# A change to a kernel

A Trainium2 kernel in raw Bass. Each change is traced through the code before it is run; then its result is given, and at the end why.

## The inputs

From the reference program:

~~~python
D_MODEL = 1024
BATCH = 1
SEQ = 512
DEPTH = 1
CHUNK = 64
Q_BLOCK = 128
SB_HEADS = 8
SB_HD = 64
SB_DIM = SB_HEADS * SB_HD
ML_HEADS = 4
ML_HD = 128
ML_DIM = ML_HEADS * ML_HD
CONV_W = 4
MEM_LEN = 256
MEM_HEADS = 4
MEM_HD = 128
MEM_DIM = MEM_HEADS * MEM_HD
N_BRANCH = 3
N_KEYS = 128
N_EXPERTS = N_KEYS * N_KEYS
PEER_HEADS = 8
PEER_QDIM = 256
PEER_HALF = PEER_QDIM // 2
PEER_TOPK = 16
PEER_BLOCK = 128
EPS = 1e-6
IN_COLS = 3 * SB_DIM + 3 * ML_DIM + 2 * ML_HEADS + ML_DIM + MEM_DIM + N_BRANCH * D_MODEL
kernel_name = "hybrid_stickbreak_mlstm_memxattn_peer"
_drawn_inputs = setup_inputs
def setup_inputs(seed: int = 0) -> dict:
    key = jax.random.key(seed)
    ks = jax.random.split(key, 26)
    def nrm(k, shape, scale):
        return jax.random.normal(k, shape, jnp.float32) * scale
    L = DEPTH
    return {
        "x": nrm(ks[0], (BATCH, SEQ, D_MODEL), 1.0),
        "mem": nrm(ks[1], (BATCH, MEM_LEN, D_MODEL), 1.0),
        "g_mix": 1.0 + nrm(ks[2], (L, D_MODEL), 0.1),
        "w_in": nrm(ks[3], (L, D_MODEL, IN_COLS), D_MODEL ** -0.5),
        "b_igate": nrm(ks[4], (L, ML_HEADS), 0.1),
        "b_fgate": 3.0 + nrm(ks[5], (L, ML_HEADS), 0.5),
        "conv_w": nrm(ks[6], (L, CONV_W, 2 * ML_DIM), 0.5),
        "conv_b": nrm(ks[7], (L, 2 * ML_DIM), 0.02),
        "ml_norm_g": 1.0 + nrm(ks[8], (L, ML_HD), 0.1),
        "mem_norm_g": 1.0 + nrm(ks[9], (L, D_MODEL), 0.1),
        "w_mem_kv": nrm(ks[10], (L, D_MODEL, 2 * MEM_DIM), D_MODEL ** -0.5),
        "q_norm_g": 1.0 + nrm(ks[11], (L, MEM_HD), 0.1),
        "k_norm_g": 1.0 + nrm(ks[12], (L, MEM_HD), 0.1),
        "w_sb_o": nrm(ks[13], (L, SB_DIM, D_MODEL), SB_DIM ** -0.5),
        "w_ml_o": nrm(ks[14], (L, ML_DIM, D_MODEL), ML_DIM ** -0.5),
        "w_mem_o": nrm(ks[15], (L, MEM_DIM, D_MODEL), MEM_DIM ** -0.5),
        "b_gate": nrm(ks[16], (L, N_BRANCH * D_MODEL), 0.1),
        "w_out": nrm(ks[17], (L, D_MODEL, D_MODEL), D_MODEL ** -0.5),
        "g_ffn": 1.0 + nrm(ks[18], (L, D_MODEL), 0.1),
        "w_peer_q": nrm(ks[19], (L, D_MODEL, PEER_HEADS * PEER_QDIM), D_MODEL ** -0.5),
        "peer_k1": nrm(ks[20], (L, PEER_HEADS, N_KEYS, PEER_HALF), PEER_HALF ** -0.5),
        "peer_k2": nrm(ks[21], (L, PEER_HEADS, N_KEYS, PEER_HALF), PEER_HALF ** -0.5),
        "peer_u": nrm(ks[22], (L, N_EXPERTS, D_MODEL), D_MODEL ** -0.5),
        "peer_v": nrm(ks[23], (L, N_EXPERTS, D_MODEL), 0.5),
    }
def setup_inputs(seed=0):
    import zlib
    import numpy as np
    out = dict(_drawn_inputs(seed))
    spreads = {}
    factors = {'b_igate': 64.0, 'conv_b': 3.348, 'q_norm_g': 3.16, 'k_norm_g': 3.259}
    for name, (base, spread) in spreads.items():
        noise = np.random.default_rng([zlib.crc32(name.encode()), seed]).standard_normal(out[name].shape)
        drawn = base * np.exp(spread * noise) if base else spread * noise
        out[name] = __import__('jax').numpy.asarray(drawn.astype(out[name].dtype))
    for name, factor in factors.items():
        out[name] = (out[name] * factor).astype(out[name].dtype)
    return out
~~~

## The kernel

This version passes the check below. Parts that the changes do not touch are left out, as marked.

~~~python
from contextlib import ExitStack
import concourse.bass as bass
import numpy as np
from concourse import mybir
F32 = mybir.dt.float32
F32R = mybir.dt.float32r
BF16 = mybir.dt.bfloat16
U32 = mybir.dt.uint32
ALU = mybir.AluOpType
ACT = mybir.ActivationFunctionType
AX = mybir.AxisListType
P = 128
T = 512
TT = T // P
D = 1024
KD = D // P
MEM = 256
MT = MEM // P
SBH, SBD = 8, 64
MLH = 4
NH = 4
HD = 128
BANK = 512
CAUSAL_AT = [0, 512, 1024, 896]
# ... lines 25 to 29 left out
NKEYS = 128
NEG = -3.0e38
GT = 8
PAIR = 2
# ... lines 34 to 40 stand in the diff
N_GATE = N_TOP + PER_BLOCK * (NBLK // 4)
PAIRS = SBH // 2
MASKED = -1.0e30
EARLY = (N_GATE + 8, N_GATE + 12, N_GATE + 16)
SPREAD = 128.0
KEEP = 1.0 - 1.0 / SPREAD
I_T, I_IF, I_N, I_KV, I_G, I_BR, I_OUT, I_PQ = 0, 16, 17, 33, 41, 65, 77, 85
# ... lines 48 to 54 left out
DVE_LOW = (0, I_IF + 1) + tuple(I_KV + d for d in (1, 2, 4, 5, 7, 8, 10, 11)) + (I_PQ - 1,)
# ... lines 56 to 58 left out
def weights_of(n):
    if n in KV_AT:
        n = I_KV + KV_AT.index(n)
    elif I_KV <= n < I_G + GATES_IN_KV:
# ... lines 63 to 68 stand in the diff
    if isinstance(value, int) and value <= 0:
        return
    eng.wait_ge(sem, value)
def build(nc, A, out, gates_dram, pre_dram, acts_dram):
    ctx = ExitStack()
    with ctx:
        def sb(name, cols, dt=F32, rows=P):
            return ctx.enter_context(nc.sbuf_tensor(name, [rows, cols], dt))
        def sem(name):
            return ctx.enter_context(nc.semaphore(name))
        ident = sb("ident", P)
# ... lines 80 to 82 left out
        eps_col = sb("eps_col", 1)
        cols = sb("cols", NCOLS)
        qg_scaled = sb("qg_scaled", 1)
        bif = sb("bif", 2, rows=4)
        sums = sb("sums", 64)
        roots = sb("roots", 64)
        rstd = sb("rstd", 64)
# ... lines 90 to 93 left out
        def carve(name, at, size, dt=F32):
            assert at + size <= STORE, (name, at + size)
            with ExitStack() as held:
                if at:
                    held.enter_context(nc.sbuf_tensor("before_" + name, [P, at], F32))
                place[name] = held.enter_context(nc.sbuf_tensor(name, [P, size], dt))
            return place[name][:, :]
# ... lines 101 to 126 left out
        rstd_b = carve("rstd_b", 51344, T)
# ... lines 128 to 141 left out
        gate_s = carve("gate_s", 45072, 4096)
        merged_r = carve_r("merged_r", 30720, 8192)
        h_res = carve("h_res", 0, 4096)
        hT_r = carve_r("hT_r", 38912, 8192)
# ... lines 146 to 152 stand in the diff
        u_raw = [carve(f"uraw{s}", at, 1024) for s, at in enumerate((12288, 13312, 22528, 23552))]
        u_pairs = [carve_r(f"u_r{s}", at, 2048) for s, at in enumerate((24576, 10240, 18432, 20480))]
        act_stage = carve("act_stage", 8192, 2048)
        qryT = carve("qryT", 26624, 2048)
# ... lines 157 to 166 left out
        onehots = [carve(f"onehots{i}", at, n * 512) for i, (at, n) in enumerate(((27648, 13), (47104, 6), (14336, 6)))]
# ... lines 168 to 182 left out
        h3 = h_res.rearrange("p (t d) -> p t d", d=D)
# ... lines 184 to 214 left out
        r_abs, r_f, r_lf, r_b, r_a, r_max, r_m, r_zero = (row(n) for n in range(8))
        r_all3 = r_all.rearrange("p (h t) -> p h t", t=T)
        S_X, S_Q, S_K, S_ML, S_H = 0, 6, 22, 30, 46
# ... lines 218 to 236 left out
        vr = vraw.rearrange("p (s c) -> p s c", c=D)
# ... lines 238 to 249 left out
        iota3 = iota_exp.bitcast(BF16).rearrange("p (k t) -> p k t", t=PAIR)
        ps = ctx.enter_context(nc.psum_tensor("ps", [P, 8 * BANK], F32))
        def bank(b, n=1):
            return ps[:, b * BANK:(b + n) * BANK]
# ... lines 254 to 260 stand in the diff
        mem_in = sem("mem_in")
        squared, rooted, scaled = sem("squared"), sem("rooted"), sem("scaled")
        turned, xT_hi, xT_out, memT_hi, memT_out = (
            sem("turned"), sem("xT_hi"), sem("xT_out"), sem("memT_hi"), sem("memT_out"))
        act_step, dve_step = sem("act_step"), sem("dve_step")
        w_in = [sem(f"w_in{s}") for s in range(4)]
# ... lines 267 to 273 stand in the diff
        pre_back = [sem(f"pre_back{s}") for s in range(4)]
        y_hi, y_lo, m_hi, m_lo = sem("y_hi"), sem("y_lo"), sem("m_hi"), sem("m_lo")
        if_ln = sem("if_ln")
        rows_made, thr_made, cols_turned, cols_out = sem("rows_made"), sem("thr_made"), sem("cols_turned"), sem("cols_out")
# ... lines 278 to 292 left out
        h_rooted, h_widened, hn_made, hT_done, hT_hi, hT_out = (
            sem("h_rooted"), sem("h_widened"), sem("hn_made"), sem("hT_done"), sem("hT_hi"), sem("hT_out"))
# ... lines 295 to 324 left out
        def _(pool):
            pool.memset(ident[:, :], 0.0).then_inc(const_set, 1)
            pool.memset(neg_tri[:, :], -1.0).then_inc(const_set, 1)
            pool.memset(neg_ones[:, :], -1.0).then_inc(const_set, 1)
            pool.memset(eps_col[:, :], EPS).then_inc(const_set, 1)
# ... lines 330 to 373 left out
            for i, done in ((0, if_low), (32, w_lo_ready)):
                pool.tensor_tensor(hi_k[:, :, 64 + i:64 + i + MLH], raw_k[:, :, i:i + MLH],
                                   hi_k[:, :, i:i + MLH].bitcast(F32), ALU.subtract).then_inc(done, 1)
# ... lines 377 to 383 left out
            low_ws(I_G + 18, I_PQ - 1 - I_G - 18)
            low_ws(I_PQ, ITEMS - I_PQ)
# ... lines 386 to 393 left out
        def _(sp):
            def load_x(i):
                sp.dma_start(xs3[:, i, :], A["x"][i * P:(i + 1) * P, :]).then_inc(x_in[i], 16)
            def load_item(n, s, skip=0, made_by_dve=1):
                wait_low_w(sp, n - 4, made_by_dve)
                w = weights_of(n) if isinstance(n, int) else n + skip
# ... lines 400 to 409 stand in the diff
                load_item(s, s)
            sp.dma_start(mems3, A["mem"].rearrange("(t p) d -> p t d", p=P)).then_inc(mem_in, 16)
            sp.dma_start(wf_raw.rearrange("p (k c) -> p k c", c=MLH),
                         A["w"][I_IF + 1].rearrange("p (k c) -> p k c", c=P)[:, :, 0:MLH]).then_inc(if_in, 16)
            sp.wait_ge(w_pool, 2)
            for n in range(4, 6):
                load_item(n, n % 4)
            sp.wait_ge(rstd_made, 1)
            sp.dma_start(acts_dram[1, 0, :].rearrange("(p t) -> p t", p=P), rstd[:, 0:TT]).then_inc(row_out, 16)
            sp.wait_ge(row_out, 16)
            sp.dma_start(rstd_p, acts_dram[1, 0, :].partition_broadcast(P)).then_inc(row_in, 16)
            for n in range(6, 8):
                load_item(n, n % 4)
            with sp.Fori(2, I_IF // 4) as i:
                for s in range(4):
                    load_item(i * 4 + s, s)
# ... lines 426 to 431 left out
            sp.dma_start(acts_dram[0, 0:4, :], r_max).then_inc(row_out, 16)
            loaded = I_KV - 1
            for m in range(24):
# ... lines 435 to 437 left out
                if m == 1:
                    sp.wait_ge(row_out, 32)
                    sp.dma_start(r_all, acts_dram[0, 0:4, :].rearrange("h t -> (h t)").partition_broadcast(P)
                                 ).then_inc(row_in, 16)
# ... lines 442 to 452 left out
            sp.dma_start(xa3, A["x"].rearrange("(t p) d -> p t d", p=P)).then_inc(xa_in, 16)
            for p in range(4, 12):
                load_item(I_BR + p, (I_BR + p) % 4)
                load_pre(p)
            def load_items(first, last, made_by_dve):
                with sp.Fori((first - I_OUT) // 4, (last - I_OUT) // 4) as i:
                    for s in range(4):
                        load_item(i * 4 + (I_OUT + s), (I_OUT + s) % 4, 1, made_by_dve)
            load_items(I_OUT, I_PQ, MIX_LOW)
            for n in range(I_PQ, I_PQ + 4):
# ... lines 463 to 475 stand in the diff
                    wait_low_u(sp, n - 4)
                sp.dma_start(u_raw[s], A["u"][n]).then_inc(u_in[s], 16)
            def load_v(n, s):
                at_least(sp, v_lo, n - 3)
                sp.dma_start(vr[:, s, :], A["v"][n]).then_inc(v_in[s], 16)
# ... lines 481 to 488 left out
            def load_act(n, s):
                at_least(sp, w_full, n - 3)
                sp.dma_start(ai3[:, s, :], acts_dram[n]).then_inc(act_back[s], 16)
            sp.wait_ge(item_done, I_OUT)
            for n in range(2):
                load_u(n, n)
            sp.wait_ge(hT_done, KD)
            for n in range(2, 4):
                load_u(n, n)
            def spill(n, s):
                sp.wait_ge(gelu_done, n + 1)
                sp.dma_start(acts_dram[n], as3[:, s, :]).then_inc(act_stored[s], 16)
# ... lines 501 to 551 left out
            for t in range(TT - 1):
                sp.wait_ge(flushed, t + 1)
                sp.dma_start(out[t * P:(t + 1) * P, :], h3[:, t, :]).then_inc(stored, 16)
            for h in range(2):
                c_ = slice(h * BANK, (h + 1) * BANK)
                sp.wait_ge(flushed, TT + h)
                sp.dma_start(out[(TT - 1) * P:TT * P, c_], h3[:, TT - 1, c_]).then_inc(stored, 16)
            sp.wait_ge(stored, 16 * (TT + 1))
        @block.tensor
        def _(pe):
            def turn(dst, src, rows_=P):
                return pe.transpose(dst, src, ident[0:rows_, 0:rows_])
            def take_item(n, made_by_dve=1):
                wait_low_w(pe, n, made_by_dve)
            def first_item(n, act, high, low, turn_last):
# ... lines 567 to 587 left out
                ins.then_inc(item_done, 1)
            def t_item(n, s, b, act, made_by_dve=1):
                take_item(n, made_by_dve)
                for k in range(KD):
                    for ww, wa in PARTS:
                        ins = pe.matmul(bank(b), wr4[:, s, ww, k * P:(k + 1) * P], act[:, wa, k, :],
                                        start=k == 0 and ww + wa == 0, stop=k == KD - 1 and ww == 1)
                ins.then_inc(item_done, 1)
            def n_item(n, s, j, b0, act, tiles, landed=None):
                take_item(n)
                for k in range(2):
                    if landed is not None:
                        pe.wait_ge(landed, (2 * j + k) // 2 + 1)
                    for t in range(tiles):
                        for ww, wa in PARTS:
                            ins = pe.matmul(bank(b0 + t), act[:, wa, 2 * j + k, t * P:(t + 1) * P],
                                            wr4[:, s, ww, k * BANK:(k + 1) * BANK],
                                            start=j == 0 and k == 0 and ww + wa == 0,
                                            stop=j == 3 and k == 1 and ww == 1, skip_group_check=True)
# ... lines 607 to 616 stand in the diff
                    ins.then_inc(turned, 1)
            def last_x():
# ... lines 619 to 626 stand in the diff
            first_item(0, xr4, xT_hi, xT_out, last_x)
            for n in range(1, 4):
                t_item(n, n % 2, n, xr4)
            pe.wait_ge(scaled, MT)
            for k in range(KD):
                for i in range(MT):
                    ins = turn(bank(4 + k // 2)[:, (k % 2 * MT + i) * P:(k % 2 * MT + i + 1) * P],
# ... lines 634 to 642 left out
            for k in range(KD):
# ... lines 644 to 646 left out
            ins.then_inc(item_done, 1)
            for b in range(4):
                if b == 0:
                    pe.wait_ge(memT_out, KD)
# ... lines 651 to 674 left out
            def turn_rows():
                pe.wait_ge(thr_made, 1)
                pe.wait_ge(y_out, PAIRS - 1)
                for i, r in enumerate((r_a, r_m)):
                    for t in range(TT):
                        at = (i * TT + t) * 4
                        ins = turn(bank(6)[:, at:at + 4], r[:, t * P:(t + 1) * P], 4)
                ins.then_inc(cols_turned, 1)
            def causal(s, kt, q0=None):
                q0 = kt if q0 is None else q0
                at = s * 3 * BANK + CAUSAL_AT[kt] + (q0 - kt) * P
# ... lines 686 to 743 left out
            def ml_values(h):
                pe.wait_ge(w_ready, h + 1)
                for t in range(TT):
                    at = (h % 2 * 3 + t // 2) * BANK + (t % 2) * (HD + 1)
# ... lines 748 to 759 left out
            pe.wait_ge(num_out, MLH)
# ... lines 761 to 771 left out
            def mem_scores(h):
                at_least(pe, mexp_ready, h - 1)
                for t in range(TT):
                    at = (h % 2) * 2 * BANK + t * MEM
# ... lines 776 to 808 left out
            def branch(b):
                pe.wait_ge(y_lo, b + 1)
                for i in range(4):
                    n, b0 = I_BR + i, 2 * i
                    take_item(b * 4 + n, MIX_LOW)
                    if isinstance(b, int) and b == 0:
                        pe.wait_ge(*((mlT_out, 2), (mlT_out, MLH), (mpT_out, NH), (my_out, NH))[i])
                    else:
                        pe.wait_ge(br_used, b * 8 + (2 * i - 6))
                    for e in range(2):
                        for k in range(4):
                            for ww, wa in PARTS:
                                at = (wa * 4 + k) * T
# ... lines 822 to 824 left out
                    ins.then_inc(item_done, 1)
# ... lines 826 to 834 left out
            def turn_second(t):
                pe.wait_ge(h_out, TT + t + 1)
                for k in range(4, KD):
                    turn_block(t, k)
            for b in range(2):
                pe.wait_ge(br_used, 20 + 4 * b)
                for j in range(4):
# ... lines 842 to 844 left out
                    if n == I_OUT + 4:
                        pe.wait_ge(h_out, TT)
# ... lines 847 to 864 left out
            out_part(2, 3).then_inc(item_done, 1)
# ... lines 866 to 869 left out
            out_part(3, 3).then_inc(item_done, 1)
# ... lines 871 to 873 left out
            pe.wait_ge(w_hi_ready, I_PQ)
# ... lines 875 to 890 left out
            ins.then_inc(item_done, 1)
# ... lines 892 to 897 left out
                                    start=True, stop=True)
                ins.then_inc(score_done, 1)
            for n in range(4):
                if n:
# ... lines 902 to 907 stand in the diff
                pe.wait_ge(pq_out, n - 3)
                t_item(I_PQ + n, (I_PQ + n) % 2, n % 4, hr4)
                for g in SCORES_AFTER.get(n, ()):
                    key_scores(g, g % 4)
            key_scores(15, 3)
            def turn_lists(t):
                pe.wait_ge(list_ready, t + 1)
                at_least(pe, list_out, t)
                for n in range(3):
                    ins = turn(bank(2)[:, n * P:(n + 1) * P], lists[t % 2].out[:, n, :])
# ... lines 918 to 943 left out
            pe.wait_ge(x2_made, KD)
# ... lines 945 to 948 left out
            def gate_group(g, s):
                pe.wait_ge(oh_ready, g + 1)
                at_least(pe, gate_out, g if s % 4 == 0 else g - 2)
                for q in range(GT):
                    for w in range(2):
                        at = (2 + 2 * (s % 4 % 3)) * BANK + q * P
# ... lines 955 to 996 left out
        def _(act):
            steps = [0]
            def link(ins):
                steps[0] += 1
                ins.then_inc(act_step, 1)
                act.wait_ge(act_step, steps[0])
# ... lines 1003 to 1008 left out
            for dst, src in ((tri_r, neg_tri[:, :]), (ones_r, neg_ones[:, :]), (ident_bf, ident[:, :]), (mask_bf, mask)):
                act.activation(dst, src, ACT.Copy).then_inc(sb_consts, 1)
# ... lines 1011 to 1015 left out
            def mem_norm():
# ... lines 1017 to 1019 left out
                act.activation(roots[:, TT:S_Q], sums[:, TT:S_Q], ACT.Sqrt, bias=eps_col[:, :],
                               scale=1.0 / D).then_inc(rooted, 1)
            def high_w(n, q):
                act.wait_ge(w_in[q], (n // 4 + 1) * 16 if isinstance(n, int) else n * 4 + (16 - 4 * q))
                at_least(act, item_done, n - 1)
                act.activation(wr4[:, q % 2, 0, :], raw3[:, q, :], ACT.Copy).then_inc(w_hi_ready, 1)
            act.wait_ge(w_half, 16)
            act.activation(wr4[:, 0, 0, 0:D // 2], raw3[:, 0, 0:D // 2], ACT.Copy).then_inc(w_hi_ready, 1)
            act.wait_ge(params_in, 16)
            for k in range(KD):
                act.wait_ge(turned, k + 1)
                act.activation(xr4[:, 0, k, :], block_bank(k), ACT.Copy,
                               scale=cols[:, C_MIX + k:C_MIX + k + 1]).then_inc(xT_hi, 1)
            square_x(3)
            act.wait_ge(squared, 1)
            act.activation(roots[:, 0:TT], sums[:, 0:TT], ACT.Sqrt, bias=eps_col[:, :], scale=1.0 / D).then_inc(rooted, 1)
# ... lines 1036 to 1039 left out
            def project(i, last=False):
                for s in range(4):
                    if last and s == 2:
                        act.wait_ge(if_in, 32)
                        act.wait_ge(w_in[I_IF % 4], (I_IF // 4 + 1) * 16)
                        link(act.activation(raw3[:, I_IF % 4, :].rearrange("p (k c) -> p k c", c=P)[:, :, 32:32 + MLH],
                                            wf_raw.rearrange("p (k c) -> p k c", c=MLH), ACT.Copy))
                    high_w(i * 4 + (s + 2), (s + 2) % 4)
            with act.Fori(1, I_IF // 4 - 1) as i:
# ... lines 1049 to 1057 stand in the diff
            high_w(I_N + 2, (I_N + 2) % 4)
            act.activation(r_abs, r_abs, ACT.Ln, bias=1.0).then_inc(if_ln, 1)
            for b in range(4):
                for j in range(4):
                    n = I_N + 4 * b + j + 2
                    if n > I_N + 2:
# ... lines 1064 to 1071 left out
            act.activation(roots[:, S_Q:S_ML], sums[:, S_Q:S_ML], ACT.Sqrt, bias=eps_col[:, :],
                           scale=1.0 / HD).then_inc(qk_rooted, 1)
# ... lines 1074 to 1077 left out
            def ln_pair(p):
# ... lines 1079 to 1084 left out
                for h in range(2):
                    act.wait_ge(act_step, steps[0] - 1 + h)
                    act.activation(lk[h], lk[h], ACT.Ln, bias=1.0).then_inc(ln_ready, 1)
            def hi_part(h):
                act.wait_ge(*((keep_ready, h + 1) if h < 2 else (keep_summed, h - 1)))
                act.activation(lkr[0][h % 2], lk[h % 2], ACT.Copy).then_inc(keep_hi, 1)
# ... lines 1091 to 1098 left out
            for p in range(PAIRS):
# ... lines 1100 to 1107 left out
                if p == 0:
                    act.wait_ge(rows_made, 1)
                    act.activation(r_m, r_m, ACT.Exp, scale=-1.0).then_inc(thr_made, 1)
            for h in range(MLH):
                act.wait_ge(d_ready, h + 1)
                act.activation(ew[h], ew[h], ACT.Exp, scale=-1.0).then_inc(e_ready, 1)
# ... lines 1114 to 1117 left out
            act.activation(roots[:, S_ML:S_H], sums[:, S_ML:S_H], ACT.Sqrt, bias=eps_col[:, :],
                           scale=1.0 / HD).then_inc(ml_rooted, 1)
            high_ws(I_G + 22)
            act.wait_ge(qk_normed, 1)
            for h in range(NH):
                act.wait_ge(qkT_done, h + 1)
                act.activation(mem_qT3[:, h, :], bank(h), ACT.Copy, scale=qg_scaled[:, 0:1]).then_inc(qkT_out, 1)
            act.wait_ge(qkT_done, NH + 1)
            act.activation(mem_kT, bank(4, 2), ACT.Copy, scale=cols[:, C_KG:C_KG + 1]).then_inc(qkT_out, 1)
            act.wait_ge(y_out, PAIRS)
            act.activation(y_r[:, 0:2048], y_sbT, ACT.Copy).then_inc(y_hi, 1)
            high_ws(I_G + 23)
            def mem_exp(h):
                act.wait_ge(mmax_ready, h + 1)
                at_least(act, mpT_done, h - 1)
                for t in range(TT):
                    at = (h % 2) * 2 * BANK + t * MEM
                    d = 8 + (h % 2) * 4 + t
                    ins = act.activation(probs[h % 2][:, t * MEM:(t + 1) * MEM], ps[:, at:at + MEM], ACT.Exp,
                                         bias=den[:, (h % 2) * 4 + t:(h % 2) * 4 + t + 1], accum_out=den[:, d:d + 1])
# ... lines 1138 to 1141 left out
            for h in range(NH):
                act.wait_ge(mpT_done, h + 1)
                at_least(act, my_done, h - 1)
                act.activation(probsT[:, h % 2, :, :], bank(4, 2).rearrange("p (m t) -> p m t", t=T),
                               ACT.Copy).then_inc(mpT_out, 1)
# ... lines 1147 to 1150 left out
            for h in range(MLH):
                act.wait_ge(mlT_done, h + 1)
                act.activation(yT[1][:, h, :], bank(h), ACT.Copy, scale=cols[:, C_MLG:C_MLG + 1]).then_inc(mlT_out, 1)
            act.wait_ge(mlT_out, MLH)
            act.activation(y_r[:, 4096:6144], y_mlT, ACT.Copy).then_inc(y_hi, 1)
            act.wait_ge(my_out, NH)
            act.wait_ge(y_lo, 2)
            act.activation(y_r[:, 8192:10240], y_memT, ACT.Copy).then_inc(y_hi, 1)
# ... lines 1159 to 1165 left out
            def merged_hi(q):
                act.wait_ge(gated, 10 + 2 * q)
                act.activation(merged_r[:, q * D:(q + 1) * D], mergedT[:, q * D:(q + 1) * D], ACT.Copy).then_inc(m_hi, 1)
# ... lines 1169 to 1177 left out
            def square_h(b, t):
                c_ = S_H + 4 * (1 - b) + t
                act.wait_ge(h_out, b * TT + t + 1)
                return act.activation(junk[:, 0:BANK], h3[:, t, b * BANK:(b + 1) * BANK], ACT.Square,
                                      accum_out=sums[:, c_:c_ + 1])
            def high_h(k):
                act.wait_ge(hT_done, k + 1)
                act.activation(hr4[:, 0, k, :], bank(k if k < 4 else k - 3), ACT.Copy,
                               scale=cols[:, C_FFN + k:C_FFN + k + 1]).then_inc(hT_hi, 1)
            for n in range(I_OUT + 2, I_PQ):
                high_w(n, n % 4)
                if n == I_OUT + 5:
                    for t in range(TT):
                        link(square_h(0, t))
                if n == I_OUT + 6:
                    for k in range(4):
# ... lines 1194 to 1205 stand in the diff
                act.wait_ge(h_widened, k + 1)
                act.activation(hn3[:, k, :], hw3[:, k % 4, :], ACT.Copy, scale=1.0 / SPREAD).then_inc(hn_made, 1)
            def score_copy(g, s):
                act.wait_ge(score_done, g + 1)
                at_least(act, score_used, g - 1)
                act.activation(sc3[:, s % 2, :], bank(4 + s % 2), ACT.Copy).then_inc(score_out, 1)
            def high_u(n, s):
                act.wait_ge(u_in[s], (n - s) * 4 + 16 if isinstance(n, int) else n * 4 + (16 - 4 * s))
                at_least(act, u_done, n - 3)
                act.activation(u2[s][:, 0, :], u_raw[s], ACT.Copy, scale=KEEP).then_inc(u_hi, 1)
            def query(n):
                act.wait_ge(item_done, I_PQ + n + 1)
                at_least(act, score_done, n - 3)
                act.activation(qryT3[:, n % 4, :], bank(n % 4), ACT.Copy).then_inc(pq_out, 1)
                if n < 14:
                    high_w(I_PQ + n + 2, (I_PQ + n + 2) % 4)
                if n == 14:
# ... lines 1223 to 1231 stand in the diff
                    act.wait_ge(act_stored[s], (n - s) * 4 if isinstance(n, int) else n * 4 - 4 * s)
                act.activation(as3[:, s, :], bank(s % 2), ACT.Gelu).then_inc(gelu_done, 1)
            for n in range(16):
                query(n)
            act.wait_ge(item_done, ITEMS)
            high_u(1, 1)
            score_copy(15, 15)
            def gate_exp(t):
                act.wait_ge(cand_top, t + 1)
                act.activation(lists[t % 2].gate, lists[t % 2].gate, ACT.Exp,
                               scale=rstd[:, S_H + t:S_H + t + 1]).then_inc(cand_exp, 1)
# ... lines 1243 to 1249 left out
            def gate_copy(g, i):
                act.wait_ge(gate_done, g + 1)
                act.activation(stage4[:, i // 4 % 2, :, (i % 4) * GT:(i % 4 + 1) * GT],
                               bank(2 + 2 * (i % 4 % 3), 2).rearrange("p (q k) -> p k q", k=NKEYS),
                               ACT.Copy).then_inc(gate_out, 1)
# ... lines 1255 to 1272 left out
            def prepare(n, s):
                act.wait_ge(v_in[s], (n - s) * 4 + 16 if isinstance(n, int) else n * 4 + (16 - 4 * s))
                at_least(act, down_done, n - 3)
                act.activation(v2[s][:, 0, :], vr[:, s, :], ACT.Copy, scale=KEEP).then_inc(v_hi, 1)
                act.wait_ge(w_full, n + 1)
                act.activation(w2[:, s, 0, :], wf[:, s % 2, :], ACT.Copy, scale=1.0 / SPREAD).then_inc(w_hi, 1)
# ... lines 1279 to 1292 left out
        def _(dve):
            steps = [0]
            def link(ins):
                steps[0] += 1
                ins.then_inc(dve_step, 1)
                dve.wait_ge(dve_step, steps[0])
# ... lines 1299 to 1301 left out
            dve.scalar_tensor_tensor(out=work[:, D:2 * D], in0=xs3[:, 2, :], scalar=1.0, in1=xs3[:, 2, :], op0=ALU.mult,
                                     op1=ALU.mult, accum_out=sums[:, 2:3]).then_inc(squared, 1)
# ... lines 1304 to 1310 left out
            dve.wait_ge(params_in, 16)
# ... lines 1312 to 1318 left out
            dve.reciprocal(rstd[:, 0:TT], roots[:, 0:TT]).then_inc(rstd_made, 1)
            dve.wait_ge(rooted, 2)
            link(dve.reciprocal(rstd[:, TT:S_Q], roots[:, TT:S_Q]))
            for i in range(MT):
                dve.tensor_scalar(mems3[:, i, :], mems3[:, i, :], rstd[:, TT + i:TT + i + 1], None,
                                  ALU.mult).then_inc(scaled, 1)
            dve.wait_ge(row_in, 16)
            link(dve.tensor_copy(rstd_b.rearrange("q (t p) -> q t p", p=P), rstd_p.rearrange("q (p t) -> q t p", p=P)))
            for n in range(4):
                dve.wait_ge(item_done, n + 1)
                dve.scalar_tensor_tensor(out=projT3[:, n, :], in0=bank(n), scalar=SBD ** -0.5, in1=rstd_b,
                                         op0=ALU.mult, op1=ALU.mult).then_inc(proj_out, 1)
            for k in range(KD):
                g_ = cols[:, C_MEM + k:C_MEM + k + 1]
                dve.wait_ge(turned, KD + k // 2 * 2 + 2)
                src = bank(4 + k // 2)[:, k % 2 * MEM:(k % 2 + 1) * MEM]
                dve.tensor_scalar(mr4[:, 0, k, :], src, g_, None, ALU.mult).then_inc(memT_hi, 1)
                dve.wait_ge(memT_hi, k + 1)
                dve.scalar_tensor_tensor(out=mr4[:, 1, k, :], in0=src, scalar=g_,
                                         in1=mr4[:, 0, k, :].bitcast(F32), op0=ALU.mult,
                                         op1=ALU.subtract).then_inc(memT_out, 1)
            def conv(g):
# ... lines 1341 to 1343 left out
                w = [cols[:, C_CONVW + g * 4 + k:C_CONVW + g * 4 + k + 1] for k in range(4)]
                link(dve.tensor_scalar(y_, x_, w[3], cols[:, C_CONVB + g:C_CONVB + g + 1], ALU.mult, ALU.add))
                for k in range(3):
                    lag = 3 - k
                    ins = dve.scalar_tensor_tensor(out=y_[:, lag:T], in0=x_[:, 0:T - lag], scalar=w[k],
                                                   in1=y_[:, lag:T], op0=ALU.mult, op1=ALU.add)
                    if k < 2:
                        link(ins)
                ins.then_inc(conv_done, 1)
            with dve.Fori(1, I_IF // 4) as i:
                for s in range(4):
# ... lines 1355 to 1365 stand in the diff
            link(dve.tensor_tensor(r_lf, r_f, r_abs, ALU.subtract))
            link(dve.tensor_tensor_scan(r_b, r_lf, r_zero, 0.0, ALU.add, ALU.add))
            link(dve.scalar_tensor_tensor(out=r_a, in0=r_max, scalar=bif[:, 0:1], in1=r_b,
                                          op0=ALU.add, op1=ALU.subtract))
            link(dve.tensor_tensor_scan(r_max, r_a, r_a, 0.0, ALU.max, ALU.max))
            dve.tensor_tensor(r_m, r_b, r_max, ALU.add).then_inc(rows_made, 1)
            natural = [sb_v3, None, ml_o3, mem_q3]
            for b in range(4):
                conv(2 * b)
                conv(2 * b + 1)
                dve.wait_ge(item_done, I_N + 4 * b + 4)
                for t in range(TT):
                    src = bank(4 * (1 - b % 2) + t)
                    if b == 1:
                        ins = dve.tensor_scalar(ml_v4[:, t, :, 0:HD], src.rearrange("p (h c) -> p h c", c=HD),
                                                rstd[:, t:t + 1], None, ALU.mult)
# ... lines 1382 to 1389 left out
            dve.tensor_reduce(sums[:, S_Q:S_K], qk_squares[:, 0:2048].rearrange("p (g c) -> p g c", c=HD), AX.X,
                              ALU.add).then_inc(qk_squared, 1)
            def take_gate(m):
                dve.wait_ge(item_done, gate_at(m) + 1)
                at_least(dve, pre_stored[m % 2], m // 2 * 16)
                dve.tensor_tensor(pre_stage[:, (m % 2) * T:(m % 2 + 1) * T], bank(gate_bank(m)), rstd_b,
                                  ALU.mult).then_inc(pre_out, 1)
            def take_kv(t):
                dve.wait_ge(item_done, KV_AT[4 * (t // MT) + 3] + 1)
                dst = mem_k3 if t < MT else mem_v3
                dve.tensor_copy(dst[:, t % MT, :], bank((4, 2)[t // MT] + t % MT)).then_inc(n_out, 1)
# ... lines 1401 to 1407 left out
            dve.tensor_reduce(sums[:, S_K:S_ML], qk_squares[:, 2048:3072].rearrange("p (g c) -> p g c", c=HD), AX.X,
                              ALU.add).then_inc(qk_squared, 1)
# ... lines 1410 to 1424 left out
            dve.tensor_tensor(k_, k_, spread(rstd[:, S_K:S_ML], 8, HD), ALU.mult).then_inc(qk_normed, 1)
# ... lines 1426 to 1428 left out
            def keep(h):
                dve.wait_ge(ln_ready, h + 1)
                dve.scalar_tensor_tensor(out=lk[h % 2], in0=region(h % 2), scalar=0.0, in1=lk[h % 2],
                                         op0=ALU.max, op1=ALU.add).then_inc(keep_ready, 1)
# ... lines 1433 to 1435 left out
                for k in (2, 1):
                    at = CAUSAL_AT[k] + P
# ... lines 1438 to 1448 left out
            def decay(h):
                if h == 0:
                    dve.wait_ge(row_in, 32)
# ... lines 1452 to 1478 left out
            def weigh(h):
                dve.wait_ge(e_masked, h + 1)
                dve.wait_ge(s_ready, h + 1)
                dve.scalar_tensor_tensor(out=ew[h], in0=region(h % 2), scalar=HD_SCALE, in1=ew[h],
                                         op0=ALU.mult, op1=ALU.mult).then_inc(w_ready, 1)
            def divide(h):
# ... lines 1485 to 1492 left out
                for t in range(TT):
                    at = (h % 2 * 3 + t // 2) * BANK + (t % 2) * (HD + 1)
# ... lines 1495 to 1504 left out
            dve.wait_ge(num_out, MLH)
            link(dve.tensor_tensor(squares, y_ml, y_ml, ALU.mult))
            dve.tensor_reduce(sums[:, S_ML:S_H], squares.rearrange("p (g c) -> p g c", c=HD), AX.X,
                              ALU.add).then_inc(ml_squared, 1)
# ... lines 1509 to 1514 left out
            dve.tensor_tensor(y_ml, y_ml, ml_o, ALU.mult).then_inc(ml_normed, 1)
# ... lines 1516 to 1521 left out
            def mem_share(h):
# ... lines 1523 to 1526 left out
                dve.tensor_tensor(p_, p_, spread(den[:, 16 + n4:20 + n4], 4, MEM), ALU.mult).then_inc(mp_ready, 1)
# ... lines 1528 to 1547 left out
            def gate_branch(b, i):
                dve.wait_ge(item_done, b * 4 + (I_BR + i + 1))
                dve.wait_ge(sig_done, b * 4 + (i + 1))
                for e in range(2):
                    g = 2 * i + e
                    g_ = gate_s3[:, i, e * T:(e + 1) * T]
                    dve.tensor_tensor(mergedT3[:, g, :] if b == 0 else g_, bank(g), g_, ALU.mult).then_inc(br_used, 1)
                if b == 0:
                    return
                for e in range(2):
# ... lines 1558 to 1560 left out
                    dve.tensor_tensor(m_, m_, g_, ALU.add).then_inc(gated, 1)
            def merged_lo(q):
                dve.wait_ge(m_hi, q + 1)
                dve.tensor_tensor(merged_r[:, 4096 + q * D:4096 + (q + 1) * D], mergedT[:, q * D:(q + 1) * D],
                                  merged_r[:, q * D:(q + 1) * D].bitcast(F32), ALU.subtract).then_inc(m_lo, 1)
# ... lines 1566 to 1574 left out
            def add_x(b, t):
                c_ = slice(b * BANK, (b + 1) * BANK)
                dve.tensor_tensor(h3[:, t, c_], bank(4 * b + t), xa3[:, t, c_], ALU.add).then_inc(h_out, 1)
            def low_h(k):
                dve.wait_ge(hT_hi, k + 1)
                dve.scalar_tensor_tensor(out=hr4[:, 1, k, :], in0=bank(k if k < 4 else k - 3),
                                         scalar=cols[:, C_FFN + k:C_FFN + k + 1], in1=hr4[:, 0, k, :].bitcast(F32),
                                         op0=ALU.mult, op1=ALU.subtract).then_inc(hT_out, 1)
            dve.wait_ge(item_done, I_OUT + 4)
            for t in range(TT):
                add_x(0, t)
            for k in range(4):
                low_h(k)
            low_w(I_PQ - 1)
            for t in range(TT):
                if t < TT - 1:
                    dve.wait_ge(out_tile, t + 1)
# ... lines 1592 to 1612 stand in the diff
                at_least(dve, x2_made, k - 2)
                for i in (k, k + 1):
                    ins = dve.tensor_tensor(hs3[:, i % 2, :], hr4[:, 0, i, :].bitcast(F32), hr4[:, 1, i, :].bitcast(F32),
                                            ALU.add)
                link(ins)
                for i in (k, k + 1):
                    dve.scalar_tensor_tensor(out=hw3[:, i % 4, :], in0=hs3[:, i % 2, :], scalar=SPREAD, in1=rstd_h,
                                             op0=ALU.mult, op1=ALU.mult).then_inc(h_widened, 1)
            def second_of(k):
                for i in (k, k + 1):
# ... lines 1623 to 1630 stand in the diff
                    return x[:, g * width:(g + 1) * width]
                for g in range(n):
                    ins = dve.max(vals[g][:, 0:8], at(src, g))
                link(ins)
                for g in range(n):
                    dve.max_index(idx[g][:, 0:8], vals[g][:, 0:8], at(src, g))
                    ins = dve.match_replace(at(src2, g), vals[g][:, 0:8], at(src, g), NEG)
                link(ins)
                for g in range(n):
                    ins = dve.max(vals[g][:, 8:16], at(src2, g))
                link(ins)
                for g in range(n):
                    ins = dve.max_index(idx[g][:, 8:16], vals[g][:, 8:16], at(src2, g))
# ... lines 1644 to 1676 left out
            def finish_lists(t):
                L = lists[t % 2]
                for n in range(2):
                    i_ = L.top.rearrange("p (h s i) -> p h s i", s=2, i=TOPK)[:, :, n, :]
                    pk = pick[n].rearrange("p (h r i) -> p h r i", r=TOPK, i=TOPK)
                    ins = dve.tensor_tensor(pk, pk, i_.unsqueeze(2).broadcast_to([P, PH, TOPK, TOPK]), ALU.mult)
                link(ins)
                for n in range(2):
                    dve.tensor_reduce(L.out[:, n, :], pick[n].rearrange("p (q i) -> p q i", i=TOPK), AX.X, ALU.add)
                dve.wait_ge(cand_exp, t + 1)
                e_ = L.gate.rearrange("p (h r) -> p h r", r=TOPK)
                link(dve.tensor_reduce(g_sum, e_, AX.X, ALU.add))
                link(dve.reciprocal(g_rec, g_sum))
                dve.tensor_tensor(L.out[:, 2, :].rearrange("p (h r) -> p h r", r=TOPK), e_, spread(g_rec, PH, TOPK),
                                  ALU.mult).then_inc(list_ready, 1)
            def take_lists(t):
                c_ = slice(t * P, (t + 1) * P)
                dve.wait_ge(list_turned, t + 1)
                dve.tensor_copy(e_bf[:, 0:2, c_], bank(2)[:, 0:2 * P].rearrange("p (n t) -> p n t", t=P))
                link(dve.tensor_copy(e_bf[:, 2, c_], bank(2)[:, 2 * P:3 * P]))
                dve.tensor_tensor(e_bf[:, 3, c_], bank(2)[:, 2 * P:3 * P], e_bf[:, 2, c_],
# ... lines 1698 to 1707 stand in the diff
                if t >= 1:
                    finish_lists(t - 1)
                winners(t)
                if t >= 1:
# ... lines 1712 to 1716 left out
            def one_hots(g, i):
# ... lines 1718 to 1729 left out
                dve.tensor_tensor(oh_tiles[3 * s + 2], oh_spare, rows_of(3), ALU.mult).then_inc(oh_ready, 1)
# ... lines 1731 to 1752 left out
            def prepare_four(c, par, first=0, last=CH):
                for s in range(first, last):
# ... lines 1755 to 1759 left out
                    dve.tensor_tensor(wf[:, s % 2, :].rearrange("p (b t) -> p b t", t=BLK),
                                      ai3[:, s, :].rearrange("p (b t) -> p b t", t=BLK), g4[:, par, :, s, :],
                                      ALU.mult).then_inc(w_full, 1)
# ... lines 1763 to 1766 left out
                    dve.scalar_tensor_tensor(out=w2[:, s, 1, :], in0=w2[:, s, 0, :].bitcast(F32),
                                             scalar=-KEEP * SPREAD, in1=wf[:, s % 2, :], op0=ALU.mult,
                                             op1=ALU.add).then_inc(w_lo, 1)
# ... lines 1770 to 1780 left out
            for q in range(TT - 1):
                dve.wait_ge(tile_done, q + 1)
                dve.scalar_tensor_tensor(out=h3[:, q, :], in0=bank(2 * q, 2), scalar=SPREAD, in1=h3[:, q, :],
                                         op0=ALU.mult, op1=ALU.add).then_inc(flushed, 1)
            for h in range(2):
                c_ = slice(h * BANK, (h + 1) * BANK)
                dve.wait_ge(tile_done, TT + h)
                dve.scalar_tensor_tensor(out=h3[:, TT - 1, c_], in0=bank(2 * TT - 2 + h), scalar=SPREAD,
                                         in1=h3[:, TT - 1, c_], op0=ALU.mult, op1=ALU.add).then_inc(flushed, 1)
def layouts(I):
    def f(n):
        return np.asarray(I[n])
    def cols(v):
# ... lines 1794 to 1825 left out
def kernel(**inputs):
# ... lines 1827 to 1835 left out
    acts_dram = nc.dram_tensor("acts_out", (N_PRE - RING, P, T), F32, kind="Internal").ap()
# ... lines 1837 to 1839 left out
~~~

## The check

Each version is built for the chip and then run in the instruction-level simulator with its race detector on. The run must end, and the outputs must be finite and agree with the reference within bounds. A version can fail by a data race, a semaphore race, a deadlock, NaN or inf, wrong values, a read of memory that it has not written, or a refusal by the build. The simulator fills memory that was never written with NaN and refuses most reads of bytes that still belong to an earlier tile. The race detector takes semaphore waits and drains, with what follows from them, as order. Queue order serves between TensorE's matmuls and transposes, except in the row-tile case below; on another engine it does not order a compute instruction's write after an earlier compute instruction's read, whatever the distance. It also counts as data races, when nothing orders them, two engines on one PSUM bank and 32-partition quadrant, reads included; two matmuls from different row tiles of one tiling mode into one bank and quadrant; and two Pool instructions in which different Q7 cores both read or both write the same 16 partitions, the cores being counted from each operand's start partition. A wait on an engine's compute instruction covers its earlier compute instructions. Most reads of SBUF or PSUM bytes last written under another tensor's name are refused, padding included.

## Change 1, to the kernel above

~~~diff
--- before.py
+++ after.py
@@ -34,7 +34,7 @@
 BLK = 32
 NBLK = T // BLK
 CH = 4
-WARM_TURNS, SPARE_TURNS = 8, 4
+WARM_TURNS = 8
 NCH = NKEYS // CH
 RING, N_PRE = 0, NKEYS
 N_TOP, PER_BLOCK = 56, 12
@@ -63,6 +63,8 @@
         n = I_G + (n - I_KV - 2) // 3
     return n + 1 if n > I_IF else n
 SCORES_AFTER = {1: (0,), 3: (1, 2), 5: (3, 4), 7: (5, 6), 9: (7, 8), 11: (9, 10), 13: (11, 12), 14: (13,), 15: (14,)}
+HN_AFTER = {6: (0, 1, 2, 3), 10: (4, 5, 6, 7)}
+WIDE_AFTER, X2_AFTER = {0: 0, 1: 2, 4: 4, 5: 6}, {3: (0, 2), 7: (4, 6)}
 EXP_AFTER, TURN_AFTER = (10, 20, 31, 44), (20, 33, 45, 52)
 C_MIX, C_MEM, C_FFN, C_BGATE, C_CONVW, C_CONVB, C_MLG, C_QG, C_KG, NCOLS = 0, 8, 16, 24, 48, 80, 88, 89, 90, 91
 def at_least(eng, sem, value):
@@ -146,7 +148,7 @@
         hn_r = carve_r("hn_r", 4096, 4096)
         x_two = carve_r("x_two", 34816, 4096)
         rstd_h = carve("rstd_h", 34304, T)
-        rstd_q = carve("rstd_q", 48128, T)
+        rstd_q = carve("rstd_q", 47104, P)
         junk = carve("junk", 47104, 1024)
         h_sum = carve("h_sum", 48128, 2 * T)
         h_wide = carve("h_wide", 49152, 4 * T)
@@ -254,7 +256,7 @@
         def block_bank(k):
             return bank(k + 1 if k < KD - 1 else 1)
         const_set, const_made = sem("const_set"), sem("const_made")
-        row_out, row_in, if_in, f_row = sem("row_out"), sem("row_in"), sem("if_in"), sem("f_row")
+        row_out, row_in, if_in = sem("row_out"), sem("row_in"), sem("if_in")
         if_low, f_sum = sem("if_low"), sem("f_sum")
         params_in, keys_in, xa_in = sem("params_in"), sem("keys_in"), sem("xa_in")
         x_in = [sem(f"x_in{i}") for i in range(TT)]
@@ -267,7 +269,7 @@
         w_hi_ready, w_lo_ready, item_done = sem("w_hi_ready"), sem("w_lo_ready"), sem("item_done")
         w_lo_dve, w_pool, w_half = sem("w_lo_dve"), sem("w_pool"), sem("w_half")
         rstd_made = sem("rstd_made")
-        h_squared, h_rstd = sem("h_squared"), sem("h_rstd")
+        h_squared, h_rstd, h_row = sem("h_squared"), sem("h_rstd"), sem("h_row")
         proj_out, n_out, pq_out, h_out, out_tile = sem("proj_out"), sem("n_out"), sem("pq_out"), sem("h_out"), sem("out_tile")
         pre_out, sig_done, br_used, gated = sem("pre_out"), sem("sig_done"), sem("br_used"), sem("gated")
         pre_stored = [sem(f"pre_stored{s}") for s in range(2)]
@@ -400,10 +402,10 @@
                 sp.dma_start(raw3[:, s, :], A["w"][w]).then_inc(w_in[s], 16)
             load_x(0)
             load_x(1)
-            sp.dma_start(cols[:, :], A["cols"]).then_inc(params_in, 16)
             load_x(2)
             sp.dma_start(raw3[:, 0, 0:D // 2], A["w"][0][:, 0:D // 2]).then_inc(w_half, 16)
             load_x(3)
+            sp.dma_start(cols[:, :], A["cols"]).then_inc(params_in, 16)
             sp.dma_start(raw3[:, 0, D // 2:D], A["w"][0][:, D // 2:D]).then_inc(w_in[0], 16)
             sp.dma_start(bif[:, :], A["bif"]).then_inc(if_in, 16)
             for s in range(1, 4):
@@ -463,13 +465,12 @@
                 load_item(n, n % 4)
             sp.wait_ge(h_out, 2 * TT)
             sp.dma_start(keysT3, A["keysT"]).then_inc(keys_in, 16)
-            load_item(I_PQ + 4, (I_PQ + 4) % 4)
-            sp.wait_ge(h_rstd, 1)
-            sp.dma_start(acts_dram[2, 0, :].rearrange("(p t) -> p t", p=P), rstd[:, S_H:S_H + TT]).then_inc(row_out, 16)
+            for n in range(I_PQ + 4, I_PQ + 8):
+                load_item(n, n % 4)
+            sp.wait_ge(h_row, 1)
+            sp.dma_start(acts_dram[2, 0, :].rearrange("(t p) -> t p", p=P), rstd_q[0:TT, :]).then_inc(row_out, 16)
             sp.wait_ge(row_out, 48)
-            sp.dma_start(rstd_q, acts_dram[2, 0, :].partition_broadcast(P)).then_inc(row_in, 16)
-            for n in range(I_PQ + 5, I_PQ + 8):
-                load_item(n, n % 4)
+            sp.dma_start(rstd_h, acts_dram[2, 0, :].partition_broadcast(P)).then_inc(row_in, 16)
             load_items(I_PQ + 8, ITEMS, len(DVE_LOW))
             def load_u(n, s):
                 if not isinstance(n, int) or n >= 4:
@@ -607,10 +608,8 @@
                 ins.then_inc(item_done, 1)
             pe.wait_ge(const_set, CONSTS)
             pe.wait_ge(const_made, 4)
-            def warm(count):
-                for i in range(count):
-                    turn(bank(0)[:, 0:P], ident[:, :])
-            warm(WARM_TURNS)
+            for i in range(WARM_TURNS):
+                turn(bank(0)[:, 0:P], ident[:, :])
             def turn_x(i, k):
                 ins = turn(block_bank(k)[:, i * P:(i + 1) * P], xs3[:, i, k * P:(k + 1) * P])
                 if i == TT - 1:
@@ -619,8 +618,6 @@
                 for i in range(TT):
                     turn_x(i, KD - 1)
             for i in range(TT):
-                if i == TT - 1:
-                    warm(SPARE_TURNS)
                 pe.wait_ge(x_in[i], 16)
                 for k in range(KD - 1):
                     turn_x(i, k)
@@ -902,6 +899,9 @@
                     t_item(I_PQ + n, (I_PQ + n) % 2, n, hr4)
                 if n == 1:
                     pe.wait_ge(keys_in, 16)
+                if n == 2:
+                    pe.wait_ge(h_rstd, 1)
+                    turn(bank(6)[0:TT, 0:P], rstd[:, S_H:S_H + TT]).then_inc(h_rstd, 1)
                 for g in SCORES_AFTER.get(n, ()):
                     key_scores(g, g)
             for n in range(4, 16):
@@ -1049,9 +1049,6 @@
                 project(i)
             project(I_IF // 4 - 1, last=True)
             high_w(I_N + 1, (I_N + 1) % 4)
-            act.wait_ge(item_done, I_N)
-            for dst, at in ((r_zero, 32), (r_f, 96), (r_max, 64)):
-                act.activation(dst, bank(0)[at:at + MLH, :], ACT.Copy).then_inc(f_row, 1)
             act.wait_ge(f_sum, 1)
             link(act.activation(r_abs, r_zero, ACT.Abs, bias=bif[:, 1:2]))
             link(act.activation(r_abs, r_abs, ACT.Exp, scale=-1.0))
@@ -1194,12 +1191,9 @@
                         high_h(k)
                     link(act.activation(roots[:, 60:61], eps_col[:, :], ACT.Sqrt))
             high_w(I_PQ, I_PQ % 4)
-            link(square_h(1, 0))
-            square_h(1, 1).then_inc(h_squared, 1)
+            for t in range(2):
+                link(square_h(1, t))
             high_w(I_PQ + 1, (I_PQ + 1) % 4)
-            act.wait_ge(h_squared, 2)
-            act.activation(roots[:, S_H:S_H + TT], sums[:, S_H:S_H + TT], ACT.Sqrt, bias=eps_col[:, :],
-                           scale=1.0 / D).then_inc(h_rooted, 1)
             for k in range(4, KD):
                 high_h(k)
             def high_hn(k):
@@ -1223,9 +1217,18 @@
                     high_u(0, 0)
                 for g in SCORES_AFTER.get(n, ()):
                     score_copy(g, g)
-                if n < KD // 2:
-                    high_hn(2 * n)
-                    high_hn(2 * n + 1)
+                if n == 0:
+                    link(square_h(1, 2))
+                    square_h(1, 3).then_inc(h_squared, 1)
+                if n == 1:
+                    act.wait_ge(h_squared, 2)
+                    act.activation(roots[:, S_H:S_H + TT], sums[:, S_H:S_H + TT], ACT.Sqrt, bias=eps_col[:, :],
+                                   scale=1.0 / D).then_inc(h_rooted, 1)
+                if n == 3:
+                    act.wait_ge(h_rstd, 2)
+                    act.activation(rstd_q[0:TT, :], bank(6)[0:TT, 0:P], ACT.Copy).then_inc(h_row, 1)
+                for k in HN_AFTER.get(n, ()):
+                    high_hn(k)
             def gelu(n, s):
                 act.wait_ge(u_done, n + 1)
                 if not isinstance(n, int) or n >= 4:
@@ -1355,11 +1358,15 @@
                     dve.wait_ge(item_done, i * 4 + (s + 1))
                     dve.tensor_tensor(projT[:, bass.ds((i * 4 + s) * T, T)], bank(s), rstd_b, ALU.mult).then_inc(proj_out, 1)
             low_w(I_IF + 1)
-            dve.wait_ge(f_row, 3)
-            link(dve.tensor_tensor(r_zero, r_zero, r_f, ALU.add))
-            dve.tensor_tensor(r_zero, r_zero, rstd_b[0:MLH, :], ALU.mult).then_inc(f_sum, 1)
-            link(dve.tensor_tensor(r_max, r_max, bank(0)[0:MLH, :], ALU.add))
-            link(dve.tensor_tensor(r_max, r_max, rstd_b[0:MLH, :], ALU.mult))
+            dve.wait_ge(item_done, I_N)
+            def scaled_row(dst, at):
+                return dve.tensor_tensor(dst, bank(0)[at:at + MLH, :], rstd_b[at:at + MLH, :], ALU.mult)
+            scaled_row(r_zero, 32)
+            link(scaled_row(r_f, 96))
+            dve.tensor_tensor(r_zero, r_zero, r_f, ALU.add).then_inc(f_sum, 1)
+            scaled_row(r_a, 0)
+            link(scaled_row(r_max, 64))
+            link(dve.tensor_tensor(r_max, r_max, r_a, ALU.add))
             dve.wait_ge(if_ln, 1)
             link(dve.tensor_scalar(r_f, r_zero, bif[:, 1:2], 0.0, ALU.add, ALU.min))
             dve.memset(r_zero, 0.0)
@@ -1592,21 +1599,13 @@
                 else:
                     dve.wait_ge(item_done, I_OUT + 8)
                 add_x(1, t)
-            for t in range(2, TT):
-                dve.wait_ge(h_out, TT + t + 1)
-                h_ = h3[:, t, BANK:D]
-                ins = dve.scalar_tensor_tensor(out=junk[:, BANK:D], in0=h_, scalar=1.0, in1=h_, op0=ALU.mult, op1=ALU.mult,
-                                               accum_out=sums[:, S_H + t:S_H + t + 1])
-                link(ins)
+            for k in range(4, KD):
+                low_h(k)
             dve.wait_ge(h_squared, 1)
             dve.tensor_tensor(sums[:, S_H:S_H + TT], sums[:, S_H:S_H + TT], sums[:, S_H + TT:S_H + 2 * TT],
                               ALU.add).then_inc(h_squared, 1)
             dve.wait_ge(h_rooted, 1)
             dve.reciprocal(rstd[:, S_H:S_H + TT], roots[:, S_H:S_H + TT]).then_inc(h_rstd, 1)
-            for k in range(4, KD):
-                low_h(k)
-            dve.wait_ge(row_in, 48)
-            link(dve.tensor_copy(rstd_h.rearrange("q (t p) -> q t p", p=P), rstd_q.rearrange("q (p t) -> q t p", p=P)))
             def widen(k):
                 dve.wait_ge(hT_out, k + 2)
                 at_least(dve, h_widened, k)
@@ -1623,8 +1622,6 @@
                     dve.wait_ge(hn_made, i + 1)
                     dve.scalar_tensor_tensor(out=x2[:, i, :], in0=hn3[:, i, :].bitcast(F32), scalar=1.0 - SPREAD,
                                              in1=hw3[:, i % 4, :], op0=ALU.mult, op1=ALU.add).then_inc(x2_made, 1)
-            widen(0)
-            widen(2)
             def top16(vals, idx, width, src, src2):
                 n = len(vals)
                 def at(x, g):
@@ -1698,10 +1695,12 @@
                                   ALU.subtract).then_inc(list_out, 1)
             for g in range(2 * PH):
                 first_lists(g)
-                if g < 4:
-                    second_of(2 * g)
-                if g < 2:
-                    widen(2 * g + 4)
+                if g == 0:
+                    dve.wait_ge(row_in, 48)
+                if g in WIDE_AFTER:
+                    widen(WIDE_AFTER[g])
+                for k in X2_AFTER.get(g, ()):
+                    second_of(k)
             dve.wait_ge(score_used, 2 * PH)
             for t in range(TT):
                 second_lists(t)
~~~

### Trace

1. The diff, in order.
- `SPARE_TURNS` and `warm` go. Eight warm turns into bank 0 stay.
- `HN_AFTER`, `WIDE_AFTER` and `X2_AFTER` reschedule the h widening.
- `rstd_q` moves from 48128 with T columns to 47104 with P columns, onto the start of `junk`.
- Semaphore `f_row` goes and `h_row` comes.
- SP: the `cols` load moves behind `load_x(3)`. Items I_PQ+4..7 load before the row trip. The trip stores `rstd_q[0:TT]` and broadcasts straight into `rstd_h`.
- PE: the spare turns go, and one transpose into bank 6 at n=2 is added.
- ACT: the three gate-row copies go. `square_h(1,2)` and `square_h(1,3)` are added at n=0, the Sqrt moves to n=1, the row copy lands at n=3, and `high_hn` runs at n=6 and n=10.
- DVE: the gate rows are read from bank 0 by `scaled_row`. `low_h(4..7)` comes earlier, the squares go, and `widen` and `second_of` sit at new g.

2. Start. Does a consumer of `cols` outrun the later load? ACT has `act.wait_ge(params_in, 16)` before its first scaled copy, and DVE waits on it too. The removed turns carried no increment, and bank 0 is not a `block_bank` (k+1 for 0..6, then 1).

3. Gate rows, values. Old: r_zero = (row32 + row96)·rstd, r_max = (row64 + row0)·rstd. New: each part is multiplied first, then added, with the same `rstd_b`. Is `rstd_b` filled at partitions 32, 64 and 96? It is copied whole from `rstd_p`, a broadcast to P partitions, so yes. The operands are one PSUM and one SBUF input, both starting at `at`, with output at 0. That is one PSUM tensor input, which the Trainium skill's PSUM page allows, and there are never two SBUF inputs in different quadrants. Starts are 0/32/64/96.

4. Gate rows, order. `dve.wait_ge(item_done, I_N)` is 17, so item 16 has finished. `scaled_row(r_zero, 32)` is unlinked, but `link(scaled_row(r_f, 96))` waits on the later one and covers it. The add then increments `f_sum`, and ACT waits for it before Abs. The r_a and r_max pair is linked in the same way before their add, and that add is linked too. `r_f` is overwritten only after that link and after `if_ln`. `memset(r_zero)` follows the linked reader and `if_ln`, which covers ACT's Abs. `r_a` is read by the linked add before its later rewrite.

5. Does PE overwrite bank 0 too soon? The wait before group b=1 is left out. In the old code a DVE read of bank 0 also followed the `f_sum` increment, so the unseen wait had to reach past it. No printed line contradicts that for the two new reads. Whether a left-out line still names `f_row` cannot be seen.

6. Squares. `square_h(1,0..2)` are linked, and (1,3) increments `h_squared` to 1. The `junk` writes are ordered by those links. DVE waits for 1, adds sums 46..49 and 50..53, and increments to 2. ACT waits for 2 at n=1, takes the Sqrt, and `h_rooted` becomes 1. DVE takes the reciprocal and `h_rstd` becomes 1. DVE's `low_h(4..7)` before it needs only `hT_hi`, which ACT gives before query 0.

7. Transpose at n=2. `turn(bank(6)[0:TT, 0:P], rstd[:, S_H:S_H + TT])` has input [128,4] and output [4,128] with a 128×128 identity, so the shape holds. Who else touches bank 6? `add_x(1,2)` on DVE read it, and it is earlier than the increment behind `pe.wait_ge(h_rstd, 1)`. Items use banks 0..3 and scores use 4 and 5. PE raises `h_rstd` to 2 only after 1, and ACT waits for 2. So the wait for 1 is met only by DVE, and the wait for 2 needs both. The gate groups reach bank 6 only after `oh_ready`. DVE gives that after `row_in` 48, which lies behind `h_row`.

8. Row trip. `rstd_q[t, p]` is token t·128+p. The DRAM view "(t p) -> t p" stores it in token order, so the broadcast into `rstd_h` is already right without the old permuting copy. Does the ACT write to `rstd_q` race with `junk`? The last junk write is `square_h(1,3)`, covered by ACT's wait for `h_squared` 2. The DMA reads the bytes under the name `rstd_q`, which wrote them. `rstd_h` at 34304 lies inside `merged_r` (30720..38912). PE's reads of that are earlier than its transpose, which ACT has awaited before `h_row`. DVE's accesses precede `h_rstd`. `row_out` 48 and `row_in` 48 keep their counts. Carvings in the left-out lines that might share 47104..47231 cannot be checked.

9. Deadlock, first part. ACT n=0: query(0), high_w(87), squares. n=1: query(1), high_w(88), score_copy(0), Sqrt. PE before its `h_rstd` wait needs items 85..87 and score 0, all available by then. SP loads 89..92, and the last waits for the low part of item 88, whose high part is made in query(1) before the Sqrt. So SP reaches `h_row`. ACT n=3: score_copy(2) needs `score_used` ≥ 1. DVE runs `first_lists(0)` before `dve.wait_ge(row_in, 48)`. Its increment is in left-out lines, but the total `2 * PH` = 16 over 16 calls implies one per call. So ACT reaches the copy, SP broadcasts, and DVE goes on.

10. Deadlock, middle. `widen(0)` at g=0 and `widen(2)` at g=1 raise `h_widened` to 4. At g=3 DVE waits for `hn_made` 1..4, with `score_used` 4. ACT must get through n=6, and its score_copy(4) at n=5 needs 3. Then `high_hn(0..3)` needs `h_widened` 1..4, which is met. `widen(4)` at g=4 needs `x2_made` 2 and `widen(6)` needs 4, and 4 stand after g=3.

11. Deadlock, last. At g=7 DVE waits for `hn_made` 5..8 with `score_used` 8. ACT's score_copy(8) at n=9 needs 7, query(10) needs `score_done` 7, and `high_hn(4..7)` needs `h_widened` 8, given at g=5. PE waits for `x2_made` KD only afterwards.

12. Slots. hw3 has four slots. `widen(4)` overwrites 0 and 1 after `second_of(0)` awaited ACT's reads through `hn_made` and its own through `x2_made`. `widen(6)` does the same for 2 and 3. hs3 reuse is guarded by `h_widened` ≥ k.

13. Weighing. No fault is found in the printed lines. The riskiest new access is the bank 6 transpose with its row copy into bytes once `junk`; `pe.wait_ge(h_rstd, 1)`, `act.wait_ge(h_rstd, 2)` and `act.wait_ge(h_squared, 2)` close it. What remains is the unseen PE wait on bank 0 and unseen carvings near 47104. The forecast is a pass.

Verdict before the run: it passes the check (chance of passing: 83 in 100).

### Result

The version passed the check.

## Why change 1 passed

A near version deadlocked:

~~~text
DeadlockException: Deadlock detected!
simulate(): machine quiescent with 21 timeline(s) still parked — deadlock:
  core 0 I-11568: parked on SemWait { wait: SyncWait { sync_type: semaphore, id: 130, ant_name: Some("w_lo_ready"), wait_mode: sem_ge_reg, wait_value: None, wait_reg: Some("SP_tmp_757") }, receive_overhead_ns: 0 }
  core 0 I-232: parked on SemWait { wait: SyncWait { sync_type: semaphore, id: 129, ant_name: Some("w_hi_ready"), wait_mode: sem_ge_reg, wait_value: None, wait_reg: Some("Pool_tmp_229") }, receive_overhead_ns: 35 }
[cut]
~~~

From that version to this one:

~~~diff
--- before.py
+++ after.py
@@ -64,5 +64,5 @@
     return n + 1 if n > I_IF else n
 SCORES_AFTER = {1: (0,), 3: (1, 2), 5: (3, 4), 7: (5, 6), 9: (7, 8), 11: (9, 10), 13: (11, 12), 14: (13,), 15: (14,)}
-HN_AFTER = {6: (0, 1), 7: (2, 3), 10: (4, 5), 11: (6, 7)}
+HN_AFTER = {6: (0, 1, 2, 3), 10: (4, 5, 6, 7)}
 WIDE_AFTER, X2_AFTER = {0: 0, 1: 2, 4: 4, 5: 6}, {3: (0, 2), 7: (4, 6)}
 EXP_AFTER, TURN_AFTER = (10, 20, 31, 44), (20, 33, 45, 52)
~~~

The tight place is the loop between ACT and DVE. At g=3 DVE runs `second_of(0)` and `second_of(2)`, which wait for `hn_made` up to 4. By then four `first_lists` have run, so `score_used` is at most 4, taking one increment per call (that line is left out).

ACT's `score_copy(6)`, in query step n=7, needs `score_used` 5. `HN_AFTER = {6: (0, 1, 2, 3), 10: (4, 5, 6, 7)}` places all four `high_hn` calls at n=6. The last score copied by then is `score_copy(4)`, which needs `score_used` 3, and the `h_widened` 4 that the calls need is given at g=1. The second round is alike: g=7 needs `hn_made` 8 with `score_used` 8, n=9 ends at `score_copy(8)`, which needs 7, and n=10 copies no score.

The near version put `high_hn(2)` and `high_hn(3)` at n=7, where the loop body issues them after `score_copy(5)` and `score_copy(6)`. ACT waits for `score_used` 5 while DVE waits for `hn_made` 3, and neither can move. Its n=11 entry would meet the same cycle with `score_copy(10)`, not run.

The printed part of the message names only SP on `w_lo_ready` and Pool on `w_hi_ready`. Both are likely downstream of ACT, whose `high_w` stops. The rule comes from the code: each engine's program is in order, so a wait blocks everything behind it.

On a chip. No chip run of this version is shown, and a pass in the simulator leaves that open.

The trace in hindsight. The forecast was right. Steps 10 and 11 decided it: they set `hn_made` 4 and 8 against `score_copy(4)` and `score_copy(8)`, needing `score_used` 3 and 7, and those counts recompute. They did not remark how thin the margin is: one query step later closes the cycle.

Step 9 inferred one `score_used` increment per call from left-out lines; the near deadlock agrees with that count. Step 5 inferred the PE wait on bank 0, and step 8 left the carvings near 47104 open. The pass settles both for the checker, along with step 5's doubt about a leftover `f_row`.

To carry over. When work on one engine is moved to a later iteration of a loop that also hands buffers back and forth with another engine, check, for each such iteration, that the waits issued before the moved work need no count that the other engine gives only after that work.
